# A change to a kernel

A Trainium2 kernel in Tile. Each change is traced through the code before it is run; then its result is given, and at the end why.

## The inputs

From the reference program:

~~~python
D_MODEL = 1024
BATCH = 1
SEQ = 1024
DEPTH = 1
HEAD_DIM = 64
DIL_GROUPS = ((128, 1), (512, 4), (2048, 16))
N_GROUPS = 3
HEADS_PER_GROUP = 4
N_ATTN_HEADS = N_GROUPS * HEADS_PER_GROUP
ATTN_W = N_ATTN_HEADS * HEAD_DIM
ATTN_OUT_W = HEADS_PER_GROUP * HEAD_DIM
BLK = 128
SGU_CHUNK = 128
SGU_GROUPS = 4
SGU_W = 512
SGU_GROUP_W = SGU_W // SGU_GROUPS
N_BRANCH = 2
IN_W = 3 * ATTN_W + 2 * SGU_W + N_BRANCH * D_MODEL
MEM_LEN = 256
MEM_HEADS = 4
MEM_HEAD_DIM = 128
MEM_W = MEM_HEADS * MEM_HEAD_DIM
D_FF = -(-8 * D_MODEL // (3 * 256)) * 256
EPS = 1e-6
kernel_name = "hybrid_dilated_attn_sgu_gated_block"
_drawn_inputs = setup_inputs
def setup_inputs(seed: int = 0) -> dict:
    key = jax.random.key(seed)
    ks = jax.random.split(key, 24)
    f32 = jnp.float32
    def nrm(k, shape, scale):
        return jax.random.normal(k, shape, f32) * scale
    def gain(k, shape):
        return 1.0 + 0.02 * jax.random.normal(k, shape, f32)
    L = DEPTH
    return {
        "x": nrm(ks[0], (BATCH, SEQ, D_MODEL), 1.0),
        "mem": nrm(ks[1], (BATCH, MEM_LEN, D_MODEL), 1.0),
        "g_mix": gain(ks[2], (L, D_MODEL)),
        "w_in": nrm(ks[3], (L, D_MODEL, IN_W), D_MODEL ** -0.5),
        "b_gate": nrm(ks[4], (L, N_BRANCH * D_MODEL), 0.1),
        "w_sgu_spatial": nrm(ks[5], (L, SGU_GROUPS, SGU_CHUNK, SGU_CHUNK), 0.5 * SGU_CHUNK ** -0.5),
        "b_sgu_spatial": 1.0 + nrm(ks[6], (L, SGU_GROUPS, SGU_CHUNK), 0.1),
        "g_sgu": gain(ks[7], (L, SGU_W)),
        "w_branch_attn": nrm(ks[8], (L, ATTN_OUT_W, D_MODEL), ATTN_OUT_W ** -0.5),
        "w_branch_sgu": nrm(ks[9], (L, SGU_W, D_MODEL), SGU_W ** -0.5),
        "w_out": nrm(ks[10], (L, D_MODEL, D_MODEL), D_MODEL ** -0.5),
        "g_cross": gain(ks[11], (L, D_MODEL)),
        "g_mem": gain(ks[12], (L, D_MODEL)),
        "w_q_cross": nrm(ks[13], (L, D_MODEL, MEM_W), D_MODEL ** -0.5),
        "w_kv_cross": nrm(ks[14], (L, D_MODEL, 2 * MEM_W), D_MODEL ** -0.5),
        "w_o_cross": nrm(ks[15], (L, MEM_W, D_MODEL), MEM_W ** -0.5),
        "g_ffn": gain(ks[16], (L, D_MODEL)),
        "w_gate_up": nrm(ks[17], (L, D_MODEL, 2 * D_FF), D_MODEL ** -0.5),
        "w_down": nrm(ks[18], (L, D_FF, D_MODEL), D_FF ** -0.5),
        "g_final": gain(ks[19], (D_MODEL,)),
    }
def setup_inputs(seed=0):
    import zlib
    import numpy as np
    out = dict(_drawn_inputs(seed))
    spreads = {}
    factors = {'g_mix': 5.16,
     'b_gate': 3.449,
     'g_sgu': 8.0,
     'g_cross': 8.0,
     'g_mem': 8.0,
     'g_ffn': 11.137,
     'g_final': 8.031}
    for name, (base, spread) in spreads.items():
        noise = np.random.default_rng([zlib.crc32(name.encode()), seed]).standard_normal(out[name].shape)
        drawn = base * np.exp(spread * noise) if base else spread * noise
        out[name] = __import__('jax').numpy.asarray(drawn.astype(out[name].dtype))
    for name, factor in factors.items():
        out[name] = (out[name] * factor).astype(out[name].dtype)
    return out
~~~

## The kernel

This version passes the check below. Parts that the changes do not touch are left out, as marked.

~~~python
# ... lines 1 to 4 stand in the diff
from concourse.masks import make_identity
from concourse._compat import with_exitstack
F32 = mybir.dt.float32
F32R = mybir.dt.float32r
I32 = mybir.dt.int32
AF = mybir.ActivationFunctionType
ALU = mybir.AluOpType
PSUM = bass.MemoryType.PSUM
P = 128
D = 1024
S = 1024
NK = D // P
NT = S // P
HALF = 512
HD = 64
GROUPS = 3
HPG = 4
ATTN_W = 768
SGU_W = 512
MEM = 256
MH = 4
MEM_W = 512
FF = 2816
NJ = FF // P
EPS = 1e-6
MASKED = 1e30
class Order:
    def __init__(self, limit):
        self.now = 0.0
        self.limit = limit
        self.live = []
        self.waiting = []
    def spawn(self, gen, delay=0.0, key=None):
        self.waiting.append([self.now + delay, gen, key])
    def _advance(self, th):
        try:
            cost, lat = next(th[1])
            self.now += cost
            th[0] = self.now + lat
        except StopIteration:
            self.live.remove(th)
    def _chains(self):
        while True:
            while self.waiting and len(self.live) < self.limit:
                self.live.append(self.waiting.pop(0))
            for th in self.live:
                if th[0] <= self.now:
                    self._advance(th)
                    break
            else:
                return
    def run(self, main):
        for cost, _ in main:
            self.now += cost
            self._chains()
        self.join()
    def busy(self, key=None):
        return any(key is None or th[2] == key for th in self.live + self.waiting)
    def join(self, key=None):
        while self.busy(key):
            self._chains()
            if self.live:
                self.now = max(self.now, min(th[0] for th in self.live))
@with_exitstack
def tile_hybrid_dilated_attn_sgu_gated_block(
    ctx: ExitStack,
    tc: tile.TileContext,
    x: bass.AP,
    mem: bass.AP,
    g_mix: bass.AP,
    w_in: bass.AP,
    b_gate: bass.AP,
    w_sgu_spatial: bass.AP,
    b_sgu_spatial: bass.AP,
    g_sgu: bass.AP,
    w_branch_attn: bass.AP,
    w_branch_sgu: bass.AP,
    w_out: bass.AP,
    g_cross: bass.AP,
    g_mem: bass.AP,
# ... lines 85 to 93 left out
):
# ... lines 95 to 112 left out
    def split(src, hi, lo, pin=False, eng=None):
        i = nc.scalar.activation(hi, src, AF.Copy)
# ... lines 115 to 189 left out
    def turn(hn, g, dst):
        for kk in range(4):
# ... lines 192 to 198 left out
            for k2 in range(2):
                gc = colc[:, g + 2 * kk + k2:g + 2 * kk + k2 + 1]
                p = ps[:, k2 * 256:(k2 + 1) * 256]
                nc.scalar.activation(hi[:, k2], p, AF.Copy, scale=gc)
# ... lines 203 to 210 left out
    order = Order(4)
# ... lines 212 to 220 left out
    def next_w(ahead=2):
        while plan and len(ready_w) < 1 + ahead:
# ... lines 223 to 234 left out
    QK_PAIRS = [(g, pr) for g in range(GROUPS) for pr in range(2)]
    GATES = D // P
    for g in range(GROUPS):
# ... lines 238 to 246 left out
    plan_w(*[chunk256(w_branch_sgu, jj * 256, 0) for jj in range(4)])
# ... lines 248 to 319 left out
    def wino(out, plain_first=False):
# ... lines 321 to 324 left out
        nc.scalar.activation(p1, a, AF.Copy)
# ... lines 326 to 387 left out
    def wino_rows(out):
# ... lines 389 to 397 left out
        for i in range(2):
            nc.scalar.activation(p1[i], a[i], AF.Copy)
# ... lines 400 to 439 left out
    qk_d = dram.tile([GROUPS, 2, 2, P, S], F32, name="qk_d")
    v_d = dram.tile([GROUPS, S, 256], F32, name="v_d")
# ... lines 442 to 463 left out
    def start():
# ... lines 465 to 470 left out
            ss = small.tile([P, 8], F32, name="ss", tag="ss")
            nc.scalar.activation(hn, xs[b], AF.Square, accum_out=ss[:, 0:1])
            r = neg_rsqrt(ss[:, 0:1], 1)
            def scale():
                for n in range(2):
                    ns = slice(n * 512, (n + 1) * 512)
                    nc.vector.scalar_tensor_tensor(hn[:, ns], xs[b][:, ns], r[:, 0:1], gb[n],
                                                   op0=ALU.mult, op1=ALU.mult)
                return hn
            return scale
        def turn_x(hn, b):
            half, t = divmod(b, 4)
            for q in range(2):
                ps = PS("psT")
                for k in range(4):
                    nc.tensor.transpose(ps[:, k * P:(k + 1) * P], hn[:, (4 * q + k) * P:(4 * q + k + 1) * P], ident)
                hi, lo = [fc[QUARTERS[half][q]][hl][:, :, t * P:(t + 1) * P] for hl in range(2)]
                split(ps.rearrange("p (k t) -> p k t", k=4), hi, lo)
        def first(b, ps):
            for n, (al, wl) in enumerate(((0, 0), (1, 0), (0, 1))):
                for k in range(NK):
                    nc.tensor.matmul(ps, lhsT=a_k(0, al, k)[:, b * P:(b + 1) * P], rhs=ws[k // 4][wl][:, k % 4],
                                     start=n == 0 and k == 0, stop=n == 2 and k == NK - 1)
        def warm(n):
            ps = PS("warm")
            for _ in range(n):
                nc.tensor.transpose(ps[:, :P], ident, ident)
        with tc.manual_schedule():
            grow = W("grow"), W("grow")
            for n in range(2):
                nc.scalar.dma_start(grow[n][:1, :], g_mix[:, n * 512:(n + 1) * 512])
            w = []
            for b in range(3):
                load_x(b)
                w.append(start_w())
            load_x(3, 4, 5)
            minus = W("minus")
            nc.vector.memset(minus[:1, :P], -1.0)
            gb = [PS("gb") for _ in range(2)]
            warm(18)
            for n in range(2):
                nc.tensor.matmul(gb[n], lhsT=minus[:1, :P], rhs=grow[n][:1, :], start=True, stop=True)
            warm(10)
            hn = {0: norm_x(0)()}
            ws = [next(w[0])]
            scale1 = norm_x(1)
            ws.append(next(w[1]))
            turn_x(hn.pop(0), 0)
            hn[1] = scale1()
            w.append(start_w())
            load_x(6, 7)
            ws.append(next(w[2]))
            vs = [[H("v") for _ in range(2)] for g in range(2)]
            for b in range(0, NT, 2):
                for c in range(4):
                    g, i = divmod(c, 2)
                    if b and b + 2 < NT and c < 2:
                        hn[b + 2 + i] = norm_x(b + 2 + i)()
                    if i == 0:
                        ps = PS("psv")
                    pi = ps[:, i * 256:(i + 1) * 256]
                    if b == 0 and g == 0:
                        first(i, pi)
                        if i == 0:
                            turn_x(hn.pop(1), 1)
                            hn[2] = norm_x(2)()
                            ws.append(next(w[3]))
                        else:
                            hn[3] = norm_x(3)()
                    else:
                        yield from token_major(ws[2 * g:2 * g + 2], b + i, pi)
                    if b + 2 < NT and c >= 2:
                        turn_x(hn.pop(b + 2 + i), b + 2 + i)
                    if i == 1:
                        o = vs[g][b // 4][:, (b % 4) * 256:(b % 4 + 2) * 256]
                        if g == 0:
                            nc.scalar.activation(o, ps, AF.Copy)
                        else:
                            nc.vector.tensor_copy(o, ps)
        turn_rows(load_rows(ROWS, nc.gpsimd), 52, slice(0, 20), slice(28, 52))
# ... lines 551 to 557 stand in the diff
    def proj_v(g):
        w = [next_w(0), next_w(0)]
        for b4 in range(2):
            t = H("v")
            for b2 in range(2):
                ps = PS("psv")
                for i in range(2):
                    yield from token_major(w, 4 * b4 + 2 * b2 + i, ps[:, i * 256:(i + 1) * 256])
                nc.scalar.activation(t[:, b2 * 512:(b2 + 1) * 512], ps, AF.Copy)
            store_v(g, b4, t)
    class QK:
        def __init__(self, g, pr):
            self.g, self.pr = g, pr
            self.t = [H("q"), H("k")]
        def add(self, which, half, x_, y_):
            g = self.g
            nc.vector.tensor_add(qk_view(g, self.t[which], half * HALF, HALF), by_dil(g, x_), by_dil(g, y_))
        def q(self, half, src):
            g = self.g
            nc.scalar.activation(qk_view(g, self.t[0], half * HALF, HALF), by_dil(g, src), AF.Copy, scale=QSCALE)
        def store(self, which):
            nc.sync.dma_start(qk_d[self.g, self.pr, which], self.t[which])
        def c11(self, a):
            self.q(0, a)
        def c22(self, v, b):
            self.add(1, 1, v, b)
        def c12(self, u, c):
            self.add(1, 0, u, c)
            self.store(1)
        def c21(self, p1, b):
            nc.vector.tensor_add(p1, p1, b)
            self.q(1, p1)
            self.store(0)
    class Act:
        def __init__(self, func, dst, bias_=(None, None)):
            self.func, self.dst, self.bias = func, dst, bias_
            self.t = [H("act") for _ in range(2)]
        def put(self, which, half, src):
            kw = {} if self.bias[which] is None else {"bias": self.bias[which]}
            nc.scalar.activation(self.t[which][:, half * HALF:(half + 1) * HALF], src, self.func, **kw)
        def add(self, which, half, x_, y_):
            nc.vector.tensor_add(x_, x_, y_)
            self.put(which, half, x_)
        def c11(self, a):
            self.put(0, 0, a)
        def c22(self, v, b):
            self.add(1, 1, v, b)
        def c12(self, u, c):
            self.add(1, 0, u, c)
            nc.scalar.dma_start(self.dst[1], self.t[1])
        def c21(self, p1, b):
            self.add(0, 1, p1, b)
            nc.scalar.dma_start(self.dst[0], self.t[0])
    def gate_bias(which, j):
        return colc[:, which * 8 + j:which * 8 + j + 1]
    def load_qk(g, pr):
        qk[g, pr] = [H("q"), H("k")]
        for which in range(2):
            nc.gpsimd.dma_start(qk[g, pr][which], qk_d[g, pr, which])
        if pr == 0:
            d = DIL[g]
            vts[g] = [H("v") for _ in range(2)]
            src = v_d[g].rearrange("(b i r) c -> i r b c", r=d, i=P)
            for t in range(2):
                o = vts[g][t].rearrange("p (n c) -> p n c", c=256)
                if d == 1:
                    nc.gpsimd.dma_start(o, src[:, 0, 4 * t:4 * t + 4])
                elif d == 4:
                    for r in range(2):
                        nc.gpsimd.dma_start(o[:, 2 * r:2 * r + 2], src[:, 2 * t + r])
                else:
                    nc.gpsimd.dma_start(o, src[:, 4 * t:4 * t + 4, 0])
    def units(g):
        if g == 0:
            return [[(0, (0,))]] + [[(b, (b - 1, b))] for b in range(1, 8)]
        if g == 1:
            its = []
            for r in (0, 2):
                its.append([(2 * r, (2 * r,)), (2 * r + 2, (2 * r + 2,))])
                its.append([(2 * r + 1, (2 * r, 2 * r + 1))])
                its.append([(2 * r + 3, (2 * r + 2, 2 * r + 3))])
            return its
        return [[(b, (b,)), (b + 1, (b + 1,))] for b in range(0, 8, 2)]
    def attn_it(g, pr, it, st):
        if (g, pr) not in oT:
            oT[g, pr] = H("oT")
        q, k = qk[g, pr]
        vt = vts[g]
        T = W("T")
        lay = []
        c = 0
        cost = 0.0
        for hh in range(2):
            S_hd = PS("psS")
            cs = c
            for (b, kbs) in it:
                n = len(kbs) * P
                S_ps = S_hd[:, c - cs:c - cs + n]
                nc.tensor.matmul(S_ps, lhsT=q[hh * HD:(hh + 1) * HD, b * P:(b + 1) * P],
                                 rhs=k[hh * HD:(hh + 1) * HD, kbs[0] * P:kbs[0] * P + n], start=True, stop=True)
                lay.append((b, kbs, hh, c, n, S_ps))
                c += n
                cost += n / P * 0.216
        for (b, kbs, hh, c0, n, S_ps) in lay:
            h = 2 * pr + hh
            col = (g * HPG + h) * 8 + b
            bt = bias[g][:, h * P:(h + 1) * P] if g == 2 else bias[g][:, h * 256 + 256 - n:(h + 1) * 256]
            nc.vector.tensor_tensor_reduce(T[:, c0:c0 + n], S_ps, bt, op0=ALU.add, op1=ALU.min,
                                           scale=1.0, scalar=3e38, accum_out=nmx[:, col:col + 1])
            nc.scalar.activation(T[:, c0:c0 + n], T[:, c0:c0 + n], AF.Exp, bias=nmx[:, col:col + 1], scale=-1.0,
                                 accum_out=den[:, col:col + 1])
        yield cost, 3.0
        E_ps = PS("psE")
# ... lines 671 to 676 stand in the diff
        else:
            nc.vector.tensor_copy(ET[:, :c], E_ps[:, :c])
        yield c / P * 0.107, 1.8
        for (b, kbs, hh, c0, n, _) in sorted(lay, key=lambda l: l[0]):
            q4, ob = divmod(b, 4)
            if q4 not in st:
                st[q4] = [PS("psO"), 0]
            O = st[q4][0]
            for j, kb in enumerate(kbs):
                v = vt[kb // 4][:, (kb % 4) * 256 + (2 * pr + hh) * HD:(kb % 4) * 256 + (2 * pr + hh + 1) * HD]
                nc.tensor.matmul(O[hh * HD:(hh + 1) * HD, ob * P:(ob + 1) * P], lhsT=v,
                                 rhs=ET[:, c0 + j * P:c0 + (j + 1) * P],
                                 start=(j == 0), stop=(j == len(kbs) - 1))
            st[q4][1] += 1
            if st[q4][1] == 8:
                d = DIL[g]
                nr = max(1, d // 2)
                o = oT[g, pr].rearrange("p (i r) -> p r i", r=d)
                if d == 1:
# ... lines 696 to 702 stand in the diff
        def add(i):
            if i < len(its):
                load_qk(*its[i])
            yield 0.0, 0.0
        for i, (g, pr) in enumerate(its):
            st = {"n": 0}
            for n, it in enumerate(units(g)):
                order.spawn(attn_it(g, pr, it, st), delay=2.0, key="attn%d" % g)
                if n == 4:
                    order.spawn(add(i + 2), key="load")
            if pr == 1:
                order.spawn(stats(g), key="stats")
        order.spawn(combine(), key="combine")
    vt_s = []
    def sv(tb, c0=0, n=512):
        return vt_s[tb // 4][:, tb % 4, c0:c0 + n]
    ssv = const.tile([P, 16], F32, name="ssv")
    rsv = const.tile([P, 8], F32, name="rsv")
    class SV:
        def put(self, ch, half, src):
            t = H("sv")
            for b2 in range(2):
                o = t[:, b2 * 512:(b2 + 1) * 512]
                nc.scalar.activation(o, src[b2], AF.Gelu_apprx_tanh)
                for i in range(2):
                    tb = 4 * half + 2 * b2 + i
                    nc.scalar.activation(src[b2][:, i * 256:(i + 1) * 256], o[:, i * 256:(i + 1) * 256], AF.Square,
                                         accum_out=ssv[:, ch * 8 + tb:ch * 8 + tb + 1])
            nc.scalar.dma_start(sv_d[4 * half:4 * half + 4, :, ch * 256:(ch + 1) * 256].rearrange("b i c -> i b c"),
                              t.rearrange("p (b c) -> p b c", c=256))
        def add(self, ch, half, x_, y_):
            for a, b in zip(x_, y_):
                nc.vector.tensor_add(a, a, b)
            self.put(ch, half, x_)
        def c11(self, a):
            self.put(0, 0, a)
        def c22(self, v, b):
            self.add(1, 1, v, b)
        def c12(self, u, c):
            self.add(1, 0, u, c)
        def c21(self, p1, b):
            self.add(0, 1, p1, b)
            nc.vector.tensor_add(ssv[:, :8], ssv[:, :8], ssv[:, 8:])
            nc.vector.tensor_copy(rsv, rsqrt(ssv[:, :8], 8, SGU_W))
    def sgu_start():
        ws_f = W("wsf")
        nc.sync.dma_start(ws_f.rearrange("p (g s) -> p g s", g=4), w_sgu_spatial[0].rearrange("g t s -> t g s"))
        for g in range(4):
            nc.gpsimd.affine_select(ws_f[:, g * P:(g + 1) * P], ws_f[:, g * P:(g + 1) * P], pattern=[[-1, P]],
                                    compare_op=ALU.is_ge, fill=0.0, base=0, channel_multiplier=1)
        sguc = H("sguc")
        consts_["sguc"] = sguc
        nc.sync.dma_start(sguc[:, 512:1024], bass.AP(tensor=b_sgu_spatial.tensor, offset=b_sgu_spatial.offset,
                                                     ap=[[0, P], [1, 512]]))
        yield 0.0, 4.0
        ps = PS("pst")
        for g in range(4):
            nc.tensor.transpose(ps[:, g * P:(g + 1) * P], ws_f[:, g * P:(g + 1) * P], ident)
        nc.vector.tensor_copy(sguc[:, :512], ps)
        yield 0.43, 0.0
    def sgu_load():
        for half in range(2):
            nc.gpsimd.dma_start(vt_s[half], sv_d[4 * half:4 * half + 4].rearrange("b i c -> i b c"))
    def sgu_norm():
        for tb in range(NT):
            nc.vector.tensor_scalar(sv(tb), sv(tb), rsv[:, tb:tb + 1], None, op0=ALU.mult)
    yS, yA = [], []
    def spatial():
        sguc = consts_["sguc"]
        for g in range(4):
            t = BIG("yS", (P, 2, S))
            yh, yl = t[:, 0], t[:, 1]
            ut = H("u")
            nc.gpsimd.dma_start(ut, u_d[g])
            for half in range(2):
                ps = PS("psm")
                for i in range(4):
                    tb = half * 4 + i
                    nc.tensor.matmul(ps[:, i * P:(i + 1) * P], lhsT=sv(tb, g * P, P),
                                     rhs=sguc[:, g * P:(g + 1) * P], start=True, stop=True)
                m = W("m")
                bsb = sguc[:, 512 + g * P:512 + (g + 1) * P][:, None, :].to_broadcast([P, 4, P])
                nc.vector.scalar_tensor_tensor(m.rearrange("p (a t) -> p a t", a=4),
                                               ps.rearrange("p (a t) -> p a t", a=4), colc[:, 16 + g:17 + g], bsb,
                                               op0=ALU.mult, op1=ALU.add)
                hs = slice(half * HALF, (half + 1) * HALF)
                nc.vector.tensor_mul(m, m, ut[:, hs])
                split(m, yh[:, hs], yl[:, hs])
                yield 0.86, 0.0
            yS.append((yh, yl))
    sc_d = dram.tile([GROUPS, 2, HPG, S], F32, name="sc_d")
    wt_d = dram.tile([GROUPS, HPG, S], F32, name="wt_d")
# ... lines 795 to 802 stand in the diff
        stT = W("stT")
        for w_, t in enumerate((nmx, den)):
            nc.tensor.transpose(ps[:32, w_ * P:(w_ + 1) * P], t[:, g * 32:(g + 1) * 32], ident)
        nc.vector.tensor_copy(stT[:32, :256], ps[:32, :256])
        d = DIL[g]
        stat = W("stat")
        for w_ in range(2):
            q = nc.sync if g < 2 else (nc.scalar, nc.gpsimd)[w_]
            q.dma_start(sc_d[g, w_].rearrange("h (b q) -> (h b) q", q=P), stT[:32, w_ * P:(w_ + 1) * P])
            src = sc_d[g, w_].rearrange("h (r c i) -> h c r i", r=d, i=64 // d)
            for h in range(HPG):
                q.dma_start(
                    stat[h * 16:(h + 1) * 16, w_ * 64:(w_ + 1) * 64].rearrange("p (r i) -> p r i", r=d), src[h])
        yield 0.22, 0.0
        for w_ in range(2):
            nc.gpsimd.tensor_copy(comb(3 * w_ + g).rearrange("p (i r) -> p i r", r=d),
                                  stat[:64, w_ * 64:(w_ + 1) * 64].rearrange("p (r i) -> p i r", r=d))
    def combine():
        while order.busy("stats"):
            yield 0.0, 1.0
        low, tot = comb(6), comb(7)
        nc.vector.tensor_tensor(low, comb(0), comb(1), op=ALU.min)
        nc.vector.tensor_tensor(low, low, comb(2), op=ALU.min)
        for g in range(3):
            nc.vector.tensor_sub(comb(g), low, comb(g))
        n_, dn_ = [consts_["comb"][:64, i * 192:(i + 1) * 192] for i in range(2)]
        nc.scalar.activation(n_, n_, AF.Exp)
        nc.vector.tensor_mul(dn_, dn_, n_)
        nc.vector.tensor_add(tot, comb(3), comb(4))
        nc.vector.tensor_add(tot, tot, comb(5))
        nc.vector.reciprocal(low, tot)
        for g in range(3):
            nc.vector.tensor_mul(comb(g), comb(g), low)
            nc.scalar.dma_start(wt_d[g].rearrange("h (c i) -> (h c) i", i=64), comb(g))
        wbc = {}
        for pr in range(2):
            for g in range(3):
                t = wbc[g, pr] = H("wbc")
                for hh in range(2):
                    src = wt_d[g, 2 * pr + hh:2 * pr + hh + 1, :]
                    (nc.scalar, nc.gpsimd)[hh].dma_start(t[hh * HD:(hh + 1) * HD, :], src.to_broadcast([HD, S]))
        for pr in range(2):
            for g in range(3):
                nc.vector.tensor_mul(oT[g, pr], oT[g, pr], wbc[g, pr])
            nc.vector.tensor_add(oT[0, pr], oT[0, pr], oT[1, pr])
            nc.vector.tensor_add(oT[0, pr], oT[0, pr], oT[2, pr])
            y = H("yAh", F32R), H("yAl", F32R)
            split(oT[0, pr], *y)
            yA.append(y)
            yield 0.0, 0.0
    mg = [[None] * 4 for _ in range(2)]
    def branch_sgu(jj):
        wb = next_w(1)
        t = big.tile([P, 2, 1024], F32, name="mg", tag="b")
        for j2 in range(2):
            nc.gpsimd.dma_start(t[:, :, j2 * 512:(j2 + 1) * 512],
                                sig_d[1, 2 * jj + j2].rearrange("p (h t) -> p h t", h=2))
        for half in range(2):
            mg[half][jj] = t[:, half]
            hs = slice(half * HALF, (half + 1) * HALF)
            for j2 in range(2):
                cs = slice(j2 * P, (j2 + 1) * P)
                ps = PS("psb")
                yield from mm3(ps, [(wb[0][:, i, cs], wb[1][:, i, cs], yS[i][0][:, hs], yS[i][1][:, hs])
                                    for i in range(4)], T512)
                m = mg[half][jj][:, j2 * 512:(j2 + 1) * 512]
                nc.vector.tensor_mul(m, m, ps)
    def branch_attn():
        wb = [next_w(1), next_w(0)]
        for half in range(2):
            hs = slice(half * HALF, (half + 1) * HALF)
            for jj in range(4):
                ga = H("sig")
                nc.gpsimd.dma_start(ga.rearrange("p (j t) -> p j t", j=2),
                                    sig_d[0, 2 * jj:2 * jj + 2, :, hs].rearrange("j p t -> p j t"))
                for j2 in range(2):
                    j = 2 * jj + j2
                    w, cs = wb[j // 4], slice((j % 4) * P, (j % 4 + 1) * P)
                    ps = PS("psa")
                    yield from mm3(ps, [(w[0][:, i, cs], w[1][:, i, cs], yA[i][0][:, hs], yA[i][1][:, hs])
                                        for i in range(2)], T512)
                    g = ga[:, j2 * 512:(j2 + 1) * 512]
                    nc.vector.tensor_mul(g, g, ps)
                nc.vector.tensor_add(mg[half][jj], mg[half][jj], ga)
    mem_ = {}
    def mem_norm():
        mt = [H("mem") for _ in range(2)]
        junk = H("junk")
        ss = small.tile([P, 8], F32, name="ss", tag="ss")
        for i in range(2):
            nc.sync.dma_start(mt[i], mem[0, i * P:(i + 1) * P, :])
            nc.scalar.activation(junk, mt[i], AF.Square, accum_out=ss[:, i:i + 1])
        r = neg_rsqrt(ss[:, :2], 2)
        for i in range(2):
            nc.vector.tensor_scalar(mt[i], mt[i], r[:, i:i + 1], None, op0=ALU.mult)
        yield 0.0, 11.0
        mT = [BIG(f"mT{hl}", (P, 8, MEM)) for hl in range(2)]
        mem_["mT"] = mT
        yield from turn(mt, G_MEM, lambda kk: tuple(mT[hl][:, 2 * kk:2 * kk + 2, :] for hl in range(2)))
    def mem_kv(step):
        if step == 0:
            order.join("mem")
            mem_["kT"] = [H("kTh", F32R), H("kTl", F32R)]
        if step == 2:
            mem_["vm"] = [H("vmh", F32R), H("vml", F32R)]
        mT, kT, vm = mem_["mT"], mem_["kT"], mem_.get("vm")
        if step < 2:
            for h in (2 * step, 2 * step + 1):
                w = next_w(1)
                ps = PS("psk")
                yield from mm3(ps[:, :MEM], [(w[0][:, k], w[1][:, k], mT[0][:, k], mT[1][:, k]) for k in range(NK)],
                               T256)
                split(ps[:, :MEM], kT[0][:, h * MEM:(h + 1) * MEM], kT[1][:, h * MEM:(h + 1) * MEM])
        else:
            ch = step - 2
            w = [next_w(1), next_w(1 if step == 2 else 0)]
            ps = PS("psv")
            for mb in range(2):
                yield from mm3(ps[:, mb * 256:(mb + 1) * 256],
                               [(mT[0][:, k, mb * P:(mb + 1) * P], mT[1][:, k, mb * P:(mb + 1) * P],
                                 w[k // 4][0][:, k % 4], w[k // 4][1][:, k % 4]) for k in range(NK)], T256)
            vv = [t.rearrange("p (m c) -> p m c", m=2)[:, :, ch * 256:(ch + 1) * 256] for t in vm]
            split(ps.rearrange("p (m c) -> p m c", m=2), vv[0], vv[1])
    h = []
# ... lines 927 to 941 left out
    def seven(kp, raw, weights, combine, done, tail, after=None, todo=()):
# ... lines 943 to 957 left out
        for s_ in range(7):
# ... lines 959 to 963 left out
            for block in [[k] for k in range(kp - t_)] + [list(range(kp - t_, kp))]:
                n0 = s_ * kp + block[0]
                while n_prep < min(n0 + 4, len(steps)):
# ... lines 967 to 985 left out
        while todo:
# ... lines 987 to 1007 left out
    def out_proj():
# ... lines 1009 to 1028 left out
        def after(s_, block):
            if block[-1] == 3 and s_ in (4, 6):
                for i in range(2):
                    order.spawn(norm_half(cT, int(s_ == 6), i, G_CROSS, "cT"),
# ... lines 1033 to 1039 left out
    def q_proj(half):
        order.join("c%d" % half)
# ... lines 1042 to 1098 left out
    def spawn_cross(half):
        for hp in range(2):
            st = {}
            for t4 in range(4):
                order.spawn(cross_it(half, hp, t4, st), delay=1.5, key="x%d" % half)
    wos = []
    def cross_out(half):
        order.join("x%d" % half)
# ... lines 1107 to 1109 left out
        for t4 in range(4):
# ... lines 1111 to 1127 left out
            if t4 % 2 == 1:
                order.spawn(norm_ff(half, t4 // 2), key="f%d" % half)
    raw_f, hm = {}, {}
    def norm_ff(half, i):
# ... lines 1132 to 1149 left out
        for kk in range(2):
            for c in range(2):
# ... lines 1152 to 1158 left out
                for k2 in range(2):
                    g = G_FFN + 4 * c + 2 * kk + k2
                    nc.scalar.activation(t[:, k2], ps[:, k2 * 256:(k2 + 1) * 256], AF.Copy, scale=colc[:, g:g + 1])
                split(t, *[fc_kk(names[c], hl, kk)[:, :, cs] for hl in range(2)])
                yield 0.43, 0.3
    def ff_plain(j):
        wg, wu = next_w(0), next_w(0)
        t = H("hmf")
        for half in range(2):
            order.join("f%d" % half)
# ... lines 1169 to 1214 left out
    def down():
# ... lines 1216 to 1244 left out
        def combine(s_, k):
            e, o = even[k], odd.get(k)
            if s_ == 0:
                nc.vector.tensor_sub(e[:, lo_], e[:, hi_], e[:, lo_])
            elif s_ == 2:
                nc.vector.tensor_add(o[:, lo_], o[:, lo_], e[:, lo_])
            elif s_ == 3:
                nc.vector.scalar_tensor_tensor(e[:, lo_], o[:, hi_], -1.0, e[:, lo_], op0=ALU.mult, op1=ALU.subtract)
        ys, ssq = {}, {}
        def square(tb, c):
            if c == 0 and tb % 2 == 0 and tb < 4 or c == 1 and tb % 2 == 0 and tb >= 4:
                ys[tb // 2] = big.tile([P, 2, D], F32, name="y", tag="b")
            if tb not in ssq:
                ssq[tb] = small.tile([P, 8], F32, name="ss", tag="ssf", bufs=4)
            y = ys[tb // 2][:, tb % 2]
            cs = slice(c * HALF, (c + 1) * HALF)
            nc.scalar.activation(y[:, cs], h[tb][:, cs], AF.Square, accum_out=ssq[tb][:, c:c + 1])
        def finish(tb):
            y = ys[tb // 2][:, tb % 2]
            ss = ssq[tb]
            nc.vector.tensor_add(ss[:, 4:5], ss[:, 0:1], ss[:, 1:2])
            r = neg_rsqrt(ss[:, 4:5], 1)
            for c in ((0, 1) if tb < 4 else (1, 0)):
                cs = slice(c * HALF, (c + 1) * HALF)
                if tb < 4:
                    nc.scalar.activation(y[:, cs], h[tb][:, cs], AF.Copy, scale=r[:, 0:1])
                    nc.gpsimd.tensor_mul(y[:, cs], y[:, cs], ng[:, cs])
                elif c == 1:
                    nc.scalar.activation(y[:, cs], y[:, cs], AF.Copy, scale=r[:, 0:1])
                else:
                    nc.vector.scalar_tensor_tensor(y[:, cs], h[tb][:, cs], r[:, 0:1], ng[:, cs],
                                                   op0=ALU.mult, op1=ALU.mult)
                if tb == NT - 1:
                    (nc.sync if c == 0 else nc.scalar).dma_start(out[0, tb * P:(tb + 1) * P, cs], y[:, cs])
            if tb < NT - 1:
                nc.sync.dma_start(out[0, tb * P:(tb + 1) * P, :], y)
        def done(s_, t, ps):
            u, l = t, 4 + t
            if s_ < 2:
                return [lambda: add_into(s_, t, ps)]
            add_into(s_, t, ps)
            if s_ == 4:
                return [lambda: square(u, 0), lambda: square(u, 1), lambda: finish(u)]
            if s_ == 5:
                def rest():
                    square(l, 1)
                    y = ys[l // 2][:, l % 2]
                    nc.gpsimd.tensor_mul(y[:, HALF:], h[l][:, HALF:], ng[:, HALF:])
                return [rest]
            if s_ == 6:
                square(l, 0)
                finish(l)
        yield from seven(KP, raw, wd, combine, done, 4)
    def main():
        yield from start()
        x_sums()
        yield from proj_v(2)
        yield from wino_rows(SV())
        for g, pr in QK_PAIRS:
            yield from wino(QK(g, pr))
        for j in (0, 2):
            yield from wino(Act(AF.Gelu_apprx_tanh, (u_d[j], u_d[j + 1])))
        for j in range(GATES):
            if j == 1:
                wo_sums(0, 4)
            if j == GATES - 1:
                order.spawn(mem_norm(), key="mem")
            yield from wino(Act(AF.Sigmoid, (sig_d[0, j], sig_d[1, j]), (gate_bias(0, j), gate_bias(1, j))))
        vt_s.extend(big.tile([P, 4, SGU_W], F32, name="sv", tag="b") for _ in range(2))
        with tc.manual_schedule():
            load_qk(0, 0)
            load_bias()
            yield from mem_kv(0)
            sgu_load()
            yield from mem_kv(1)
            load_qk(0, 1)
            order.spawn(sgu_start(), key="sgu")
            yield from mem_kv(2)
            spawn_attn()
            yield from mem_kv(3)
        sgu_norm()
        order.join("sgu")
# ... lines 1327 to 1336 stand in the diff
        yield from q_proj(0)
        spawn_cross(0)
        yield from q_proj(1)
        order.join("x0")
        spawn_cross(1)
        yield from cross_out(0)
        yield from cross_out(1)
        yield from ff_plain(0)
        for j in range(1, NJ):
            yield from wino(Hidden(j), plain_first=j == 1)
            if j % 3 == 0 and j < 13:
                wd_sums(j - 3, min(j, KP))
        yield from down()
    order.run(main())
def _bias_table():
    import numpy as np
    import math
    def pow2(n):
        start = 2.0 ** (-8.0 / n)
        return [start ** (i + 1) for i in range(n)]
    n = GROUPS * HPG
    c = 2 ** int(math.floor(math.log2(n)))
    s = pow2(c) + pow2(2 * c)[0::2][: n - c]
    slopes = np.array(sorted(s, reverse=True), dtype=np.float32).reshape(GROUPS, HPG)
    tab = np.empty((P, 2560), np.float32)
    steps = (np.arange(P)[:, None] + P) - np.arange(2 * P)[None, :]
    ok = (steps >= 0) & (steps <= 128)
    for g, d in ((0, 1), (1, 4)):
        dist = (np.clip(steps, 0, None) * d).astype(np.float32)
        for h in range(HPG):
            tab[:, g * 1024 + h * 256:g * 1024 + (h + 1) * 256] = np.where(ok, slopes[g, h] * dist, np.float32(MASKED))
    st = np.arange(P)[:, None] - np.arange(P)[None, :]
    ok = (st >= 0) & (st % 2 == 0)
    dist = (np.clip(st, 0, None) * 8).astype(np.float32)
    for h in range(HPG):
        tab[:, 2048 + h * P:2048 + (h + 1) * P] = np.where(ok, slopes[2, h] * dist, np.float32(MASKED))
    return tab
_INS = ["x", "mem", "g_mix", "w_in", "b_gate", "w_sgu_spatial", "b_sgu_spatial", "g_sgu", "w_branch_attn",
        "w_branch_sgu", "w_out", "g_cross", "g_mem", "w_q_cross", "w_kv_cross", "w_o_cross", "g_ffn",
        "w_gate_up", "w_down", "g_final"]
_OUTS = [((1, S, D), "float32")]
def kernel(**inputs):
    import numpy as _np
    import concourse.bacc as _bacc
    import concourse.tile as _tile
    from concourse import mybir as _mybir
    from concourse.bass_utils import run_bass_kernel_spmd as _run
    nc = _bacc.Bacc("TRN2", target_bir_lowering=False, num_devices=1)
    arrays, args = {}, []
    consts = {"bias_tab": _bias_table()}
    for name in _INS + list(consts):
        a = _np.ascontiguousarray(inputs[name] if name in inputs else consts[name])
        arrays[f"in_{name}_dram"] = a
        args.append(nc.dram_tensor(f"in_{name}_dram", a.shape, _mybir.dt.from_np(a.dtype), kind="ExternalInput").ap())
    for i, (shape, dtype) in enumerate(_OUTS):
        dt = _mybir.dt.from_np(_np.dtype(dtype))
        args.append(nc.dram_tensor(f"out_{i}_dram", shape, dt, kind="ExternalOutput").ap())
    with _tile.TileContext(nc) as tc:
        tile_hybrid_dilated_attn_sgu_gated_block(tc, *args)
    r = _run(nc, [arrays], core_ids=[0])
    return r.results[0]["out_0_dram"]
~~~

## The check

Each version is built for the chip and then run in the instruction-level simulator with its race detector on. The run must end, and the outputs must be finite and agree with the reference within bounds. A version can fail by a data race, a semaphore race, a deadlock, NaN or inf, wrong values, a read of memory that it has not written, or a refusal by the build. The simulator fills memory that was never written with NaN and refuses most reads of bytes that still belong to an earlier tile. Tile gives a tile its slot at its first write; tiles of one tag take their slots in the order in which the code first writes them, while other ready work may be reordered; a deadlock over slots is found when the kernel is built.

## Change 1, to the kernel above

~~~diff
--- before.py
+++ after.py
@@ -1,4 +1,5 @@
 from contextlib import ExitStack
+from itertools import islice
 import concourse.bass as bass
 import concourse.tile as tile
 from concourse import mybir
@@ -551,7 +552,7 @@
         for g in range(2):
             for b4 in range(2):
                 store_v(g, b4, vs[g][b4])
-    qk, vts, oT = {}, {}, {}
+    qk, vts, oT, exps = {}, {}, {}, {}
     def store_v(g, b4, t):
         nc.sync.dma_start(v_d[g, b4 * 512:(b4 + 1) * 512].rearrange("(b i) c -> i b c", i=P),
                           t.rearrange("p (b c) -> p b c", c=256))
@@ -671,6 +672,7 @@
         for j in range(c // P):
             nc.tensor.transpose(E_ps[:, j * P:(j + 1) * P], T[:, j * P:(j + 1) * P], ident)
         ET = W("ET")
+        exps[g] = exps.get(g, 0) + 1
         st["n"] += 1
         if st["n"] % 2:
             nc.scalar.activation(ET[:, :c], E_ps[:, :c], AF.Copy)
@@ -696,7 +698,10 @@
                     o = o[:, :, q4 * 512:(q4 + 1) * 512]
                 else:
                     o = o[:, q4 * nr:(q4 + 1) * nr, :]
-                nc.scalar.activation(o, O.rearrange("p (r i) -> p r i", r=nr), AF.Copy)
+                if d == 1:
+                    nc.scalar.activation(o, O.rearrange("p (r i) -> p r i", r=nr), AF.Copy)
+                else:
+                    nc.vector.tensor_copy(o, O.rearrange("p (r i) -> p r i", r=nr))
         yield c / P * 0.2, 0.0
     def spawn_attn():
         its = [(g, pr) for g in range(GROUPS) for pr in range(2)]
@@ -795,8 +800,8 @@
     def comb(i):
         return consts_["comb"][:64, i * 64:(i + 1) * 64]
     def stats(g):
-        while order.busy("attn%d" % g):
-            yield 0.0, 1.0
+        while exps.get(g, 0) < 2 * len(units(g)):
+            yield 0.0, 0.5
         if g == 0:
             consts_["comb"] = H("comb")
         ps = PS("pst")
@@ -1327,10 +1332,12 @@
         yield from spatial()
         for jj in range(2):
             yield from branch_sgu(jj)
+        third = branch_sgu(2)
+        yield from islice(third, 8)
         for g in range(GROUPS):
             order.join("attn%d" % g)
-        for jj in range(2, 4):
-            yield from branch_sgu(jj)
+        yield from third
+        yield from branch_sgu(3)
         order.join("combine")
         yield from branch_attn()
         yield from out_proj()
~~~

### Trace

1. The diff, hunk by hunk:
 - The import adds `islice`.
 - A Python dict `exps` is added.
 - `attn_it` increments `exps[g]` at the "ET" tile, after the transposes into "psE".
 - The "psO" to `oT` copy moves to VectorE for d = 4 and 8.
 - `stats(g)` polls `exps[g]` against `2 * len(units(g))` every 0.5, where it polled `busy("attn%d")` every 1.0.
 - `main` takes eight steps of `branch_sgu(2)` before the three attention joins, and the rest after. This touches tag "b", "psb" and the weight stream.

2. Does the new count cover every statistic? `len(units(g))` is 8, 6 and 4. Two pairs give 16, 12 and 8 calls of `attn_it`, and each increments once. Within a call, the `tensor_tensor_reduce` that writes `nmx[:, col:col + 1]` and the Exp that writes `den` are traced before `yield cost, 3.0`, hence before the increment. For g = 2, the units over b = 0..7, two pairs and two `hh` write 32 columns, which match `g*32:(g+1)*32`. The transposes in `stats` therefore come after all writers in program order, and Tile's dependencies cover them.

3. Is `consts_["comb"]` made before group 1 or 2 uses it? `stats(0)` joins `live` ahead of `stats(1)`, and `_chains` scans from the front. Its count of 16 is met long before `exps[1]` reaches 12. The name exists by then.

4. Is the moved copy legal? The source is one fp32 PSUM tensor, the output is fp32 SBUF, and the engine is VectorE. The Trainium skill (PSUM page) lets VectorE read PSUM. For d = 4, nr = 2: `o[:, q4*2:(q4+1)*2, :]` has 2 x 256 elements and `O` has 512. For d = 8, nr = 4: 4 x 128 = 512. Shapes agree, and each engine change is followed by Tile's semaphores.

5. Does splitting `branch_sgu(2)` disturb a stream? `next_w(1)` is called once at its start, then `branch_sgu(3)` calls it, so the order is kept. `islice` does not close `third`. A "psb" group may stay open across the joins, but attention writes other PSUM tiles. The "mg" tile takes a "b" slot earlier than before. Its DMA may wait on a slot whose owner is not printed. The "b" holders in `load_bias` are left out, so no deadlock can be shown. With a group of 12 matmuls behind each "psb", eight steps may or may not reach the multiply; `mm3` is left out.

6. What else did the old wait in `stats` guard? `busy("attn%d")` was false only when each `attn_it` had ended, its third part included. `combine` waits only by `while order.busy("stats")`, and then reads `oT[g, pr]`. The writes of `oT` sit in the third part, after `yield c / P * 0.107, 1.8`, which is past the increment. The removed wait was thus the only printed thing that placed `combine` behind the last `oT` copy. The attention joins are in `main` and do not hold `combine`, which runs inside those joins as a live chain.

7. Which `oT` bytes are late? For (2, 1) the four units are b = 0,1 / 2,3 / 4,5 / 6,7. Each adds 4 to `st[q4][1]`. q4 = 0 reaches 8 in the second unit and q4 = 1 in the fourth. Half of `oT[2, 1]` is first written by the third part of the last chain, a4.

8. Can `combine` be traced before that part? Let a4 enter its second part at T. There c = 512, so the cost is 0.428 and its third part is due at T + 0.428 + 1.8 = T + 2.228. `stats(2)` sees 8 at its next poll, at most about T + 0.93, pays 0.22, resumes with no latency and ends at about T + 1.15. `combine` polls each 1.0, so it starts at about T + 2.15 at the latest, when no other chain's cost intervenes. That is before T + 2.228.

9. Is `combine` already live then? The limit is 4, and the queue ends a1, a2, a3, a4, `stats(2)`, `combine`. It enters when a2 ends. A chain takes 0.864 + 3.0 + 0.428 + 1.8 + 0.8, about 6.9, and starts are staggered by roughly 2 once the pipeline is full. a2 starts about 4 before a4 and ends near a4's second part. So `combine` is probably live in the window. A lockstep arrangement would let a4, earlier in `live`, go first, but the costs of 0.864, 0.428 and 0.8 spread the chains.

10. Does granularity rescue it? In `join`, `now` moves to the smallest due time, so polls are on time. Under `main`, a step of a few tenths, or a3's third part at 0.8, can push the polls later and let a4 win through its list position. The window makes the early start likely, not certain; T512 and the exact phase are not printed.

11. Does the yield inside `combine` help? It traces pr = 0 first, whose `oT[2, 0]` is done by then. Then `yield 0.0, 0.0` makes it ready at once while a4 still sleeps, so pr = 1 follows: `nc.vector.tensor_mul(oT[2, 1], oT[2, 1], wbc[2, 1])`. Its right half has no writer yet in program order. Tile can only derive an edge from a traced write, so this is a read of bytes not written under that tile. The later a4 copy would also put unweighted values there after the sum, but the read comes first.

12. Weighing: counts, shapes, names and the engine move hold, and the slot question stays open on unseen lines. The leading fault is `combine` reading `oT[2, 1]` before its q4 = 1 copy is traced, since `stats` no longer implies that attention has finished. The forecast is a read of unwritten memory. The way to a pass is a chain phase in which a4's third part runs first.

Verdict before the run: it reads memory that it has not written, or goes out of bounds (chance of passing: 30 in 100).

### Result

The version read memory that it had not written, or went out of bounds.

~~~text
RuntimeError: Attempt to read data for sbuf tensor oT_4901 (id: 573) accessed memory that's potentially conflicting with
  - k_4312 (line 107, id: 501)
~~~

## Trying a fix

Step 11 found it, on the grounds of steps 6 to 10. `oT_4901` is the tile read before all its bytes were written; the conflicting bytes still belong to `k_4312`, the older tile. Line 107 goes with `k_4312`. `combine` must again wait for the attention chains; `stats` may keep its early start.

~~~diff
--- before.py
+++ after.py
@@ -824,5 +824,5 @@
                                   stat[:64, w_ * 64:(w_ + 1) * 64].rearrange("p (r i) -> p i r", r=d))
     def combine():
-        while order.busy("stats"):
+        while order.busy("stats") or any(order.busy("attn%d" % g) for g in range(GROUPS)):
             yield 0.0, 1.0
         low, tot = comb(6), comb(7)
~~~

The key stays busy until each `attn_it` has ended, so every `oT` copy is traced before `combine` multiplies. All attention chains are queued ahead of `combine` and none waits for it, so polling cannot block them, and the early `stats` and the split `branch_sgu(2)` stay. What remains is a new slot deadlock from the later `combine`, since the buffer counts are not printed, or another fault hidden so far. That risk is modest. Chance of passing: 86 in 100.

The patched version passed the check.

The run confirms that the patched version passes the check; it was not run on a chip. The patch cures the fault but adds more order than needed: only the products that read `oT` need the wait, while the weights in `comb` and the loads into `wbc` do not. Their overlap with the last attention chains is given up; the early `stats` and the split `branch_sgu(2)` stay. A wait just before the loop with `nc.vector.tensor_mul(oT[g, pr], oT[g, pr], wbc[g, pr])` would be enough for the reads of `oT`. Whether the earlier `H("wbc")` tiles find slots rests on buffer counts that are not printed.

## Why change 1 failed

Tile can order a read only behind writes already traced. Before the change, `while order.busy("attn%d" % g)` in `stats` kept `combine` behind every `oT` copy, because `combine` waits for `stats`. The count in `exps` stands for the statistics alone. By the code a chip would be harmed too: stale bytes would enter the sum, and the late copy would land after its tile had been used (not run).

The trace in hindsight. The forecast was right, and by the right cause. Step 6 decided it; the arithmetic of steps 7 and 8 holds.

Step 11 is false in "Its right half has no writer yet": through `"p (i r) -> p r i"` with r = 8, q4 = 1 covers residues 4 to 7, that is four of every 8 columns.

Steps 9 and 10 rested on a guessed stagger and on the unprinted T512. The result settles that an early trace does occur. Step 5's doubt about tag "b" and the steps of `mm3` used left-out lines; the patched version keeps that split and passes.

To carry over. When a wait on finished generators is replaced by a count taken midway through them, list every later reader that relied on the old wait, directly or through another generator, and check that each write it reads is still traced before that reader is, by the new wait or by another one.
